# Two-layer trunk with top-k attention, retention heads and gated output projection

A Trainium2 kernel in Tile, and a series of changes to it. Each change is traced through the code, then its result is given.

The kernel runs two layers over 512 tokens and 2048 channels: modulated normalisation, an input projection, sparse softmax attention with a position bias, decayed retention, gating and an output projection with a residual. Float32 operands are split into an F32R high part and its remainder, so that one product becomes three matmuls summed in PSUM. Projection chunks stream from HBM, and task generators for rotary tables, bias tables, retention and attention are interleaved between them, kept in step by `flags`. Tiles share tagged slots: 28 for `g`, two for `mw`, four for `px`, and one for each `A` and `HP` tag. The tile framework derives the semaphores from each tile's access history, and a tile takes its slot at its first write.

## The inputs

The reference program's inputs, by name, type and shape:

~~~text
x: float32 [1, 512, 2048]
c: float32 [1, 2048]
positions: int32 [1, 512]
rel_bias: float32 [32, 8]
norm_gain: float32 [2, 2048]
w_mod: float32 [2, 2048, 6144]
b_mod: float32 [2, 6144]
w_in: float32 [2, 2048, 7504]
q_norm_gain: float32 [2, 128]
k_norm_gain: float32 [2, 128]
ret_norm_gain: float32 [2, 1024]
w_out: float32 [2, 2048, 2048]
~~~

## The kernel

This version passes the check below. Parts that the changes do not touch are left out, as marked.

~~~python
import math
from collections import deque
from contextlib import ExitStack
import numpy as np
import concourse.bass as bass
import concourse.tile as tile
from concourse import mybir
from concourse._compat import with_exitstack
F32 = mybir.dt.float32
F32R = mybir.dt.float32r
BF = mybir.dt.bfloat16
I32 = mybir.dt.int32
AF = mybir.ActivationFunctionType
OP = mybir.AluOpType
PSUM = bass.MemoryType.PSUM
DRAM = bass.MemoryType.DRAM
AX = mybir.AxisListType
P = 128
T = 512
NB = T // P
D = 2048
KT = D // P
DEPTH = 2
HA = 8
HB = 8
N_IN = 7504
QA, KA, VA, GA, QI, KI, WI, QB, KB, VB, GB = (
    0, 1024, 1152, 1280, 2304, 3328, 3392, 3408, 4432, 5456, 6480)
EPS = 1e-6
NEG = -1e30
REPL = -3e38
TOPK = 128
TI = T - TOPK
GBUFS = 28
QC = 256
W12, W11, W22, S3, S1, S2, S4 = range(7)
SEVEN = [("P1", W11, "B11"), ("P6", S2, "T2"), ("P7", S3, "T3"), ("P5", S1, "T1"),
         ("P2", W12, "B21"), ("P4", W22, "T4"), ("P3", S4, "B22")]
BUD = 4.0
MWBUFS = 2
MODN = [{"QA": 0.5, "GA": 1.0, "GB": 1.5, "OUT": 1.65}, {"QK": 0.5, "GA": 1.0}]
DEBUG = False
PLAN = [("S", 0, 0), ("E", 0, 0, 2, 0), ("S", 0, 1), ("E", 0, 0, 2, 1), ("E", 1, 0, 2),
# ... lines 44 to 46 left out
NE = 8
EARLY = [max(it[3] for it in PLAN if it[0] == "E" and it[1] == i) for i in range(NE)]
LATER = (0, 1, 2, 3, 6, 7)
FREE = (2, 3, 4)
RMOD = 4.0
RBIAS, KBIAS = 6.0, 3
REST = [(0, 2, k) for k in range(16)] + [(1, q, k) for k in range(16) for q in (0, 1)] + [(1, 2, k) for k in range(16)]
HVA = 2
M0AHEAD = 4
MX0 = 2
WA, WS, WL = 24, 4, 8
C_ID, C_C, C_CAUS, C_INV, C_THR, C_BLK, C_ONE, C_END = 0, 128, 144, 272, 273, 274, 278, 279
C_BM, C_NG, C_RG, C_QG, C_KG, C_RB, C_RS, C_TOP, C_ALL = (
    C_END + n for n in (0, 96, 128, 144, 146, 148, 156, 164, 165))
def shape_constants():
# ... lines 62 to 69 left out
    for k in range(1, 16):
        thr.append(float(math.ceil(16.0 * 2.0 ** (3.0 * k / 16.0) - 1e-9)))
    cst[:, C_THR] = -np.tile((np.array(thr, np.float64) - 0.5).astype(np.float32), 4)
    for t in range(4):
# ... lines 74 to 82 left out
def laid_out(host):
    cst, dec = shape_constants()
    prm = np.zeros((P, C_ALL - C_END), np.float32)
    def put(c0, rows):
        prm[:, c0 - C_END:c0 - C_END + rows.shape[0]] = rows.T
# ... lines 88 to 94 left out
    put(C_RB, np.tile(rel, (4, 1)).T)
    put(C_RS, np.tile(np.concatenate([np.zeros_like(rel[:1]), rel[:31]]), (4, 1)).T)
    put(C_TOP, np.tile(rel[31], 16)[None])
# ... lines 98 to 113 left out
def hybrid_trunk(ctx, tc, xt, positions, wmod, w_in, w_out, cst_d, dec_d, out):
    nc = tc.nc
    arena = ctx.enter_context(tc.tile_pool(name="arena", bufs=1))
    ring = ctx.enter_context(tc.tile_pool(name="ring", bufs=3))
    gen = ctx.enter_context(tc.tile_pool(name="gen", bufs=GBUFS))
    small = ctx.enter_context(tc.tile_pool(name="small", bufs=1))
    psum = ctx.enter_context(tc.tile_pool(name="psum", bufs=4, space=PSUM))
    dram = ctx.enter_context(tc.tile_pool(name="dram", bufs=1, space=DRAM))
# ... lines 122 to 129 left out
    def G(name, dt=F32):
        return gen.tile([P, T], dt, name=name, tag="g")
    def gen_mw(name, dt=F32):
        return gen.tile([P, D], dt, name=name, tag="mw", bufs=MWBUFS)
    def MW():
        return gen_mw("mw")
    def PX(name):
        return psum.tile([P, T], F32, name=name, tag="px")
    def A(i, name, dt=F32):
        return arena.tile([P, T], dt, name=name, tag=f"A{i}")
    def sm(name, n, tag=None, bufs=1, dt=F32):
        return small.tile([P, n], dt, name=name, tag=tag or name, bufs=bufs)
    def f(a):
        return a.bitcast(F32)
    def transposed(o, i, idn):
        nc.tensor.transpose(o, i, idn)
    cst = sm("cst", C_ALL)
    posi = gen.tile([P, T], I32, name="posi", tag="g")
# ... lines 148 to 155 left out
    xs_d = [xt.rearrange("(k p) t -> k p t", p=P), dram.tile([KT, P, T], F32, name="xs1")]
    bias_d = dram.tile([NB, P, HA, T], F32, name="bias_d")
# ... lines 158 to 160 left out
    def bm(l, o, n):
        return cst[:, C_BM + 3 * KT * l + o:C_BM + 3 * KT * l + o + n]
    def ng(l, o, n):
        return cst[:, C_NG + KT * l + o:C_NG + KT * l + o + n]
    MD = [sm(f"md{l}", 3 * KT) for l in range(DEPTH)]
    MB = [sm(f"mb{l}", 3 * KT) for l in range(DEPTH)]
# ... lines 167 to 171 left out
    def mod_col(l, q, k):
        n = 2 * k + q if q < 2 else 2 * KT + k
        return MD[l][:, n:n + 1]
    tasks = deque()
    flags = set()
    def spawn(g):
        tasks.append(g)
    def fill(budget):
# ... lines 180 to 204 left out
    def seven_load(t, g, ch):
        w, col = g.W, g.cols[0][0]
        row = 2 * ch * P * D + col
        for o, at, gap in ((0, QC, P * D - QC), (2 * QC, 0, P * D + QC)):
            dma(t[:, o:o + 2 * QC].rearrange("p (b c) -> p b c", c=QC),
                bass.AP(tensor=w.tensor, offset=w.offset + row + at, ap=[[D, P], [gap, 2], [1, QC]]))
    def seven_hi(i):
# ... lines 212 to 214 left out
        h = ring.tile([P, 1024], F32R, name="wh", tag="wh")
# ... lines 216 to 228 left out
    def seven_lo(i):
        h, s, pieces = whl[i]
        lo = ring.tile([P, 1024], F32R, name="wl", tag="wl")
# ... lines 232 to 234 left out
        def part(q):
            if q < 3:
                return h[:, q * QC:(q + 1) * QC], lo[:, q * QC:(q + 1) * QC]
            c0 = (q - 3) * QC
            sh, sl, c = next(p for p in pieces if p[2].start <= c0 < p[2].stop)
            o = c0 - c.start
            return sh[:, o:o + QC], sl[:, o:o + QC]
        whl[i] = h, lo, part
    def load_chunk(i):
        g, ch = stream[i]
        t = G("wf") if i in FREE else ring.tile([P, 1024], F32, name="wf", tag="wf")
# ... lines 246 to 256 left out
    def split_hi(i):
# ... lines 258 to 262 left out
        h = G("wh", F32R) if i in FREE else ring.tile([P, 1024], F32R, name="wh", tag="wh")
        act(h[:, :n], wf[i][:, :n], AF.Copy)
        whl[i] = h
    def split_lo(i):
# ... lines 267 to 271 left out
        lo = G("wl", F32R) if i in FREE else ring.tile([P, 1024], F32R, name="wl", tag="wl")
        tt(lo[:, :n], wf.pop(i)[:, :n], f(whl[i][:, :n]), op=OP.subtract)
        whl[i] = (whl[i], lo)
    def ahead(nd, ns, nh=0):
        while st["dma"] < min(nd, len(stream)):
            load_chunk(st["dma"])
            st["dma"] += 1
        while st["hi"] < min(max(ns, nh), len(stream)):
            split_hi(st["hi"])
            st["hi"] += 1
            if st["split"] < ns:
                split_lo(st["split"])
                st["split"] += 1
        while st["split"] < min(ns, len(stream)):
            split_lo(st["split"])
            st["split"] += 1
# ... lines 288 to 310 left out
    def chunk_mm(i, only=None, late=None):
        g, ch = stream[i]
        if g.ps is None:
            g.ps = [psum.tile([P, T], F32, name=f"pj{n}", tag=g.pool) for n in range(g.nt)]
# ... lines 315 to 350 left out
    def mod_end(l, a, n):
        tt(MD[l][:, a:a + n], MD[l][:, a:a + n], MB[l][:, a:a + n], op=OP.add)
# ... lines 353 to 356 left out
    def mod0_loads(lim=None):
        while m0["load"] < len(steps0):
# ... lines 359 to 363 left out
            if lo == 0:
# ... lines 365 to 372 left out
                else:
                    m0_tile[b] = arena.tile([P, D], F32, name="mw0", tag=f"HP{k[1]}")
# ... lines 375 to 390 left out
        def load(j, lo):
            if j < len(REST):
                if lo == 0:
                    tiles[j] = MW()
                dma(tiles[j][:, lo:lo + D // 2], wmod[2 * KT + j][:, lo:lo + D // 2])
# ... lines 396 to 408 left out
    HP = {}
    def HLT(k, name):
        if k % 2 == 0:
            HP[k // 2] = arena.tile([P, 4 * T], F32R, name=name, tag=f"HP{k // 2}")
        o = 2 * T * (k % 2)
        t = HP[k // 2][:, o:o + 2 * T]
        return t[:, :T], t[:, T:]
# ... lines 416 to 426 left out
    def put_y(k, yt):
        hh, hl = HLT(k, "y")
        act(hh, yt, AF.Copy)
        tt(hl, yt, f(hh), op=OP.subtract)
        Hh[k], Hl[k] = hh, hl
    YT = {}
    def put_seven(p, y0, y1):
        a, b = slice(0, QC), slice(QC, 2 * QC)
        hp = arena.tile([P, 4 * T], F32R, name="y", tag=f"HP{p}")
# ... lines 436 to 457 left out
    def hact(k):
        return Hh[k], Hl[k]
    def add_sq(ssq, xt, k):
        if k == 0:
            act(ssq, xt, AF.Square)
        else:
            q = G("sq")
            act(q, xt, AF.Square)
            tt(ssq, ssq, q, op=OP.add)
    wz = sm("wz", P, dt=BF)
    nc.vector.memset(wz, 0.0)
    def warm(n):
        if n:
            ps = PX("pw")
            for _ in range(n):
                mm(ps[:, :P], wz, wz, start=True, stop=True)
    HALF = (slice(0, T // 2), slice(T // 2, T))
    def rstd_col(pss, n, then=None, tag="px"):
# ... lines 476 to 482 left out
        for c in HALF:
            pb = psum.tile([P, T], F32, name="prb", tag=tag)[:, c]
# ... lines 485 to 488 left out
    def copy_rstd():
        state["rstd"] = G("rstd")
        for c, pb in zip(HALF, state.pop("prb")):
            act(state["rstd"][:, c], pb, AF.Copy)
    X = {}
    state = {}
    def load_x(k):
        X[k] = A(k, "xT")
        dma(X[k], xs_d[0][k])
    def row_sums(ps, q, col):
        for j in range(NB):
            mm(ps[:, col + j:col + j + 1], q[:, j * P:(j + 1) * P], ones, start=True, stop=True)
        return col + NB
    def bcast_c(i):
        ps = PX("pc")
        for j in range(4):
            n = 4 * i + j
            mm(ps[:, j * P:(j + 1) * P], cs[:, n:n + 1].to_broadcast([P, P]), ident, start=True, stop=True)
        return ps
    def make_xr(k):
        if "prb" in state:
            for c, pb in zip(HALF, state["prb"]):
                tt(X[k][:, c], X[k][:, c], pb, op=OP.mult)
        else:
            tt(X[k], X[k], state["rstd"], op=OP.mult)
        return X[k]
    def make_h0(k, xr):
        hv = G("hv") if k < HVA else xr
        hh, hl = HLT(k, "h")
        act(hh, xr, AF.Identity, bias=mod_col(0, 0, k), scale=mod_col(0, 1, k))
        if k < HVA:
            ts(hv, xr, mod_col(0, 1, k), mod_col(0, 0, k), op0=OP.mult, op1=OP.add)
        else:
            act(hv, xr, AF.Identity, bias=mod_col(0, 0, k), scale=mod_col(0, 1, k))
        yield
        tt(hl, hv, f(hh), op=OP.subtract)
        Hh[k], Hl[k] = hh, hl
        yield
    def start():
        rot, bias = rot_tables(), bias_tables()
        for k in range(KT):
            load_x(k)
        dma(posi, bass.AP(tensor=positions.tensor, offset=positions.offset, ap=[[0, P], [1, T]]))
        mod0_loads(4)
        ahead(2, 0)
# ... lines 534 to 536 left out
        act(cs, cst[:, C_C:C_C + KT], AF.Silu)
        act(sm("dummy", 1), cs[:, :1], AF.Sqrt, bias=eps, scale=0.0)
        bias_parts()
        pc = [bcast_c(i) for i in range(4)]
        def put_c(i):
            v = cb[:, i * T:(i + 1) * T]
            if i % 2:
                nc.vector.tensor_copy(v, pc[i])
            else:
                act(v, pc[i], AF.Copy)
        put_c(1)
        put_c(3)
        ind, pend = {}, []
        def get_ind(u):
            ind[u] = indicators(*UNITS[u], list(ind_tiles()), [0])
        def begin(u):
            pend.append(unit_mm(*UNITS[u], ind[u]))
        def flush(n=0):
            while len(pend) > n:
                unit_end(*pend.pop(0))
        pss = psum.tile([P, T], F32, name="prs", tag="pj")
        ssq, col = G("ssq"), 0
        for k in range(KT):
# ... lines 560 to 563 left out
            if k % 3 == 0 and 0 < k < KT - 1:
                col = row_sums(pss, q, col)
                warm(WS if k < 12 else WL)
            elif k:
                tt(ssq, ssq, q, op=OP.add)
        col = row_sums(pss, ssq, col)
        act(onesr, ident, AF.Copy, bias=1.0, scale=0.0)
        mod0_add()
        rstd_col(pss, col, None, "pj")
        mod0_add()
        pos_tables()
# ... lines 575 to 581 left out
        ahead(3, 2)
        get_ind(1)
        flush()
        st.update(have=0, t=RMOD, tb=0.0, done=0)
        hgen, xr = {}, {}
        def add_later():
            t, t2 = later.popleft()
            tt(t, t, t2, op=OP.add)
        def get_xr(k):
            if k < KT and k not in xr:
                xr[k] = make_xr(k)
        def mod_step():
            if m0["add"] < len(steps0):
                b, lo, hi = steps0[m0["add"]]
                if b % 2 and hi == D:
                    get_xr(b // 2)
                k, end, size = mod0_add()
            else:
                end, size = False, 1
            for j in list(hgen):
                next(hgen.pop(j))
                st["have"] = j + 1
            if end:
                hgen[k] = make_h0(k, xr.pop(k))
                next(hgen[k])
                if k == 1:
                    next(hgen.pop(k))
                    st["have"] = k + 1
            return size
        st["have"] = 1
        ahead(7, 2)
        late, after = [], None
        for i, only, kend, cost in WORK:
            while st["have"] < kend:
                if DEBUG:
                    print("forced", i, st["have"], kend)
                mod_step()
            if kend == 2 and len(ind) == NEU:
                flags.add("early")
                ahead(5, 4)
                for u in range(1, NEU):
                    begin(u)
                    flush(1)
                flush()
                ind.clear()
            end = only is None or only == stream[i][0].kper - 1
            ahead(max(st["done"] + 3, i + 1), max(st["done"] + 1, i + 1))
            chunk_mm(i, only, late)
            st["done"] += end
            ns = st["done"] + 1 if end else 0
            ahead(0, 0, st["done"] + 2 if end else 0)
            st["t"] += cost
            unit = False
            if st["have"] >= KBIAS:
                if "pos" not in flags:
                    flags.add("pos")
                    next(bias)
                    for l in range(DEPTH):
                        ts(gqk[l], cst[:, C_QG + l:C_QG + l + 1], cst[:, C_KG + l:C_KG + l + 1], P ** -0.5,
                           op0=OP.mult, op1=OP.mult)
                st["tb"] += cost
                unit = st["tb"] >= RBIAS
                st["tb"] -= RBIAS * unit
            if unit:
                next(bias)
            ahead(ns + 3, ns)
            while st["t"] >= RMOD:
                st["t"] -= RMOD * mod_step()
            if m0["add"] == len(steps0) and not hgen and later:
                add_later()
            for ev, n, ps in late:
                ev(n, ps)
            late.clear()
            while stores and st["have"] > 1:
                stores.popleft()()
            if unit:
                next(bias)
        while later:
            add_later()
        X.clear()
        st["i"] = NS
        while stores:
            stores.popleft()()
        def bias_rest():
            while ("idx", 0) not in flags:
                yield 0.0, False
            flags.discard("hold")
            yield from bias_tables()
        flags.add("hold")
        for _ in bias:
            pass
        spawn(rot)
        spawn(bias_rest())
    def pre_l1(ch):
        for k in (2 * ch + 4, 2 * ch + 5):
            if 6 <= k < KT:
                make_h(1, k, X[k], state["rstd"])
        if ch == 7:
            X.clear()
    hp = {}
    def make_hh(k, hf):
        c = HALF[hf]
        if not hf:
            hp[k] = G("u")
            Hh[k], Hl[k] = HLT(k, "h")
        u = hp[k] if not hf else hp.pop(k)
        stt(u[:, c], X[k][:, c], mod_col(1, 1, k), state["prb"][hf], op0=OP.mult, op1=OP.mult)
        act(Hh[k][:, c], u[:, c], AF.Identity, bias=mod_col(1, 0, k))
        stt(Hl[k][:, c], u[:, c], mod_col(1, 0, k), f(Hh[k][:, c]), op0=OP.add, op1=OP.subtract)
    def s_halves(i):
        g = stream[i][0]
        w = [whl.pop(i + d) for d in range(3)]
        g.ps = [psum.tile([P, T], F32, name=f"pj{n}", tag=g.pool) for n in range(g.nt)]
        for hf in range(2):
            for d in range(3):
                for k in (2 * d, 2 * d + 1):
                    if hf or d:
                        make_hh(k, hf)
                for n in (2 * hf, 2 * hf + 1):
                    for kk in range(2):
# ... lines 702 to 709 left out
    later = deque()
    def rot_tables():
        pos = tab["pos"]
        ang, n, r = G("ang"), G("nn"), G("rr")
        ts(ang, pos, cst[:, C_INV:C_INV + 1], None, op0=OP.mult)
        magic = 12582912.0
        ts(n, ang, 1.0 / (2 * math.pi), magic, op0=OP.mult, op1=OP.add)
        ts(n, n, magic, None, op0=OP.subtract)
        c1 = 6.28125
        c2 = float(np.float32(2 * math.pi - c1))
        c2 = float(np.frombuffer((np.frombuffer(np.float32(c2).tobytes(), np.uint32) & np.uint32(0xFFFFF000)).tobytes(), np.float32)[0])
        c3 = 2 * math.pi - c1 - c2
        stt(r, n, -c1, ang, op0=OP.mult, op1=OP.add)
        yield 2.0, False
        stt(r, n, -c2, r, op0=OP.mult, op1=OP.add)
        stt(r, n, -c3, r, op0=OP.mult, op1=OP.add)
        lim = 3.1415925
        ts(ang, r, lim, -lim, op0=OP.min, op1=OP.max)
        sin = sm("sin", T)
        cos = sm("cos", T)
        act(sin[0:64], ang[0:64], AF.Sin, scale=-1.0)
        act(sin[64:128], ang[64:128], AF.Sin)
        yield 1.5, False
        ts(r, r, math.pi / 2, None, op0=OP.add)
        ts(n, r, math.pi, -2 * math.pi, op0=OP.is_gt, op1=OP.mult)
        tt(r, r, n, op=OP.add)
        ts(r, r, lim, -lim, op0=OP.min, op1=OP.max)
        act(cos, r, AF.Sin)
        tab["sin"], tab["cos"] = sin, cos
        flags.add("rot")
        yield 1.8, False
# ... lines 741 to 749 left out
    def bias_parts():
# ... lines 751 to 759 left out
        for i in range(3):
# ... lines 761 to 764 left out
            parts.append(b)
        tab.update(top=top, parts=parts)
    UNITS = [(3, (0,)), (3, (1,))]
    NEU = len(UNITS)
    UNITS += [(j, tuple(range(q, q + n))) for j, n in ((0, 4), (1, 2), (2, 1), (3, 1)) for q in range(0, 8, n)
              if (j, (q,)) not in UNITS]
    def ind_tiles(tile_=None):
        for i in range(2):
            t = gen.tile([P, 2 * T], BF, name="ind", tag="g") if tile_ is None else tile_[:, 2 * T * i:2 * T * (i + 1)]
            for u in range(2):
                yield t[:, u * T:(u + 1) * T]
    def indicators(j, qs, ind, ms):
        w = P * (j + 1)
        for m in ms:
            for tau, v in enumerate(ind):
                col = 32 * j + 4 * qs[m] + tau
                act(v[:, m * w:(m + 1) * w], tab["pos"][:, :w], AF.Sign, bias=tab["pt"][:, col:col + 1], scale=-1.0)
        return ind
    def unit_mm(j, qs, ind):
        w = P * (j + 1) * len(qs)
        ps = PX("pb")
        for i in range(3):
            for tau in (3, 0, 1, 2):
                mm(ps[32 * tau:32 * tau + 32, :w], tab["parts"][i], ind[tau][:, :w],
                   start=i == 0, stop=i == 2, tile_position=(0, 32 * tau))
        return j, qs, ps
    def unit_end(j, qs, ps):
        w = P * (j + 1)
        bt = G("bt")
        act(bt[:, :w * len(qs)], ps[:, :w * len(qs)], AF.Identity, bias=tab["top"])
        def store(m, q):
            (dma if st["i"] else nc.gpsimd.dma_start)(out=bias_d[j].rearrange("(q r) h s -> q (r h) s", q=8)[q][:, :w],
                                                      in_=bt[:, m * w:(m + 1) * w])
        for m, q in enumerate(qs):
            stores.append(lambda m=m, q=q: store(m, q))
    todo = deque(UNITS[NEU:])
    def bias_tables():
        def take(n):
            units = [todo.popleft() for _ in range(min(n, len(todo)))]
            t = gen.tile([P, 8 * T], BF, name="ind", tag="mw", bufs=MWBUFS) if n > 1 and units else None
            return [(j, qs, indicators(j, qs, list(ind_tiles(t and t[:, 4 * T * m:4 * T * (m + 1)])), range(len(qs))))
                    for m, (j, qs) in enumerate(units)]
        ready, made, ind = None, 0, None
        def piece():
            nonlocal ready, made, ind
            if not todo or "hold" in flags and not made:
                return
            j, qs = todo[0]
            ind = ind if made else list(ind_tiles())
            indicators(j, qs, ind, [made])
            made += 1
            if made == len(qs):
                todo.popleft()
                ready, made = (j, qs, ind), 0
        early = not st["i"]
        if early:
            piece()
        yield 0.0, False
        while early and (ready or made or todo and "hold" not in flags):
            now, ready = ready, None
            piece()
            done = now and unit_mm(*now)
            yield 0.0, False
            if done:
                unit_end(*done)
            while st["i"] and stores:
                stores.popleft()()
            yield 0.0, False
        nxt = [] if early else take(1)
        while nxt:
            now, nxt = nxt, []
            for u in [unit_mm(*u) for u in reversed(now)]:
                unit_end(*u)
            while stores:
                stores.popleft()()
            nxt = take(2)
            yield 0.0, False
        if not todo:
            flags.add("bias")
    def layer(l):
        W_in, W_out = w_in[l], w_out[l]
        first = l == 0
        L = {}
        def evac_s(j, ps):
            if j == 0:
                L["VH"], L["VL"] = G("vah", F32R), G("val", F32R)
                L["KT"], L["KI2"] = G("ktok"), G("ki2")
                L["WI"] = sm("wi", NB * 16, bufs=1)
                L["ssk"] = sm("ssk", NB)
            s = slice(j * P, (j + 1) * P)
            act(L["KT"][:, s], ps[:, 0:P], AF.Copy)
            act(L["VH"][:, s], ps[:, P:2 * P], AF.Copy)
            nc.vector.tensor_copy(L["KI2"][:, j * P:j * P + 64], ps[:, 256:320])
            tt(L["VL"][:, s], ps[:, P:2 * P], f(L["VH"][:, s]), op=OP.subtract)
            nc.vector.tensor_copy(L["WI"][:, j * 16:(j + 1) * 16], ps[:, 320:336])
            nc.vector.tensor_copy(L["KI2"][:, j * P + 64:(j + 1) * P], L["KI2"][:, j * P:j * P + 64])
            if j == NB - 1:
                spawn(s_task())
        def s_task():
            ki2, kt, ssk = L["KI2"], L["KT"], L["ssk"]
# ... lines 865 to 895 left out
        SAB = {}
        def evac_qi(base):
            def ev(n, ps):
                nt = base + n
                sa = A(2 * nt, "sa", F32R)[:, :TI]
                sb = A(2 * nt + 1, "sb", F32R)[:, :TI]
                ps = ps[:, :TI]
                act(sa[0:64], ps[0:64], AF.Copy)
                act(sb[64:128], ps[64:128], AF.Copy)
                tt(sa[64:128], ps[0:64], f(sa[0:64]), op=OP.subtract)
                tt(sb[0:64], ps[64:128], f(sb[64:128]), op=OP.subtract)
                SAB[nt] = (sa, sb)
                spawn(idx_task(nt))
# ... lines 909 to 948 left out
        def evac_vb(half):
            def ev(j, ps):
                m = sm("vm", 4, bufs=2 * NB)
                t = G("vc")
                for n in range(4):
                    act(t[:, n * P:(n + 1) * P], ps[:, n * P:(n + 1) * P], AF.Copy, accum_out=m[:, n:n + 1])
                ts(m, m, -1.0 / P, None, op0=OP.mult)
                vc[half, j] = t, m
            return ev
        def evac_qk(g):
            got = {}
            def ev(n, ps):
                if n == 0 and first:
                    need("rot")
                if n == 0 and g == 0:
                    need(("idx", l))
                b = A(2 * n, "rb_")
                t = A(8 + 2 * g + n, "ra_") if 2 * g + n < 8 else G("ra_")
                act(b[0:64], ps[64:128], AF.Copy)
                act(b[64:128], ps[0:64], AF.Copy)
                tt(t, ps, tab["cos"], op=OP.mult)
                got[n] = (b, t)
                if n == 3:
                    spawn(rot_task(g, got))
            return ev
        def rot_task(g, got):
            hl = {}
            for n in (0, 2, 1, 3):
# ... lines 977 to 986 left out
                if n == 3:
                    spawn(ret_task(2 * g + 1, hl[1], hl[3]))
                yield 1.8, n in (0, 1)
        def ret_task(h, q, k):
            (qh, ql), (kh, kl) = q, k
            while h > 0 and ("sc", l, h - 1) not in flags:
                yield 0.0, False
            dk, dk2 = G("dec"), G("dec2")
            dma(dk, dec_d[h][:, :T])
            dma(dk2, dec_d[h][:, T:])
            vh, vl = G("vh", F32R), G("vl", F32R)
            o = (h % 4) * P
            for j in range(NB):
                v, m = vc[h // 4, j]
                v, m = v[:, o:o + P], m[:, h % 4:h % 4 + 1]
                act(vh[:, j * P:(j + 1) * P], v, AF.Identity, bias=m)
                stt(vl[:, j * P:(j + 1) * P], v, m, f(vh[:, j * P:(j + 1) * P]), op0=OP.add, op1=OP.subtract)
            yield 0.8, True
            S = {}
            def scores(ps, o, j, c0):
                n = T - c0
                kb = slice(j * P, (j + 1) * P)
                dst = ps[:, o:o + n]
                mm(dst, kh[:, kb], qh[:, c0:], start=True, stop=False)
                mm(dst, kh[:, kb], ql[:, c0:], start=False, stop=False)
                mm(dst, kl[:, kb], qh[:, c0:], start=False, stop=True)
            def split(ps, d, width, more=0):
                s, sh, sl = G("s"), G("sh", F32R), G("sl", F32R)
                w = width + more
                tt(s[:, :w], ps[:, :w], d[:, :w], op=OP.mult)
                if more:
                    tt(s[:, width - more:width], s[:, width - more:width], s[:, width:w], op=OP.add)
                act(sh[:, :width], s[:, :width], AF.Copy)
                tt(sl[:, :width], s[:, :width], f(sh[:, :width]), op=OP.subtract)
                return sh, sl
            ps = PX("psc")
            scores(ps, 0, 0, 0)
            a = split(ps, dk, T)
            S[0] = (a, 0)
            ps = PX("psc")
            scores(ps, 0, 1, P)
            a = split(ps, dk, 384)
            S[1] = (a, 0)
            qx = sm("qx", 2 * P, tag="pair", dt=F32R)
            act(qx[:, :P], f(qh[:, T - P:]), AF.Copy)
            act(qx[:, P:], f(ql[:, T - P:]), AF.Copy)
            yield 2.2, False
            ps = PX("psc")
            scores(ps, 0, 2, 2 * P)
            mm(ps[:, 2 * P:], kh[:, 3 * P:], qx, start=True, stop=False)
            mm(ps[:, 2 * P:3 * P], kl[:, 3 * P:], qx[:, :P], start=False, stop=True)
            a = split(ps, dk2, 3 * P, P)
            S[2], S[3] = (a, 0), (a, 256)
            flags.add(("sc", l, h))
            yield 1.1, False
            ps = PX("pret")
            for j in range(NB):
                (sh, sl), o = S[j]
                n = T - j * P
                vb = slice(j * P, (j + 1) * P)
                dst = ps[:, T - n:]
                mm(dst, vh[:, vb], sh[:, o:o + n], start=j == 0, stop=False)
                mm(dst, vh[:, vb], sl[:, o:o + n], start=False, stop=False)
                mm(dst, vl[:, vb], sh[:, o:o + n], start=False, stop=j == NB - 1)
            sq = G("rsq")
            act(sq, ps, AF.Square)
# ... lines 1053 to 1059 left out
            ps = PX("pvar")
            mm(ps, onesr, sqh, start=True, stop=False)
            mm(ps, onesr, sql, start=False, stop=True)
            act(sq, ps, AF.Sqrt, bias=eps, scale=1.0 / P)
            r = G("rinv")
            nc.vector.reciprocal(r, sq)
            yield 4.3, False
            stt(y, y, cst[:, C_RG + HB * l + h:C_RG + HB * l + h + 1], r, op0=OP.mult, op1=OP.mult)
            Y[8 + h] = y
            flags.add(("ret", l, h))
            yield 0.6, False
        Y = {}
        def evac_qa(g):
            got = {}
            def ev(j, ps):
                if j == 0:
                    need(("sc", l, HB - 1))
                    got["ss"] = sm("ssq4", 4 * NB, bufs=2)
                q = got[j] = G("qtok")
                act(q, ps, AF.Copy)
                scr = G("qsq")
                for n in range(4):
                    act(scr[:, :P], ps[:, n * P:(n + 1) * P], AF.Square,
                        accum_out=got["ss"][:, 4 * j + n:4 * j + n + 1])
                if j == NB - 1:
                    spawn(rq_task(g, got))
            return ev
        def rq_task(g, got):
            rq = got["ss"]
            act(rq, rq, AF.Sqrt, bias=eps, scale=1.0 / P)
            nc.vector.reciprocal(rq, rq)
            if g == 0:
                L["KX"] = sm("kx", 2 * P, tag="pair", dt=F32R)
                act(L["KX"][:, :P], f(L["KH"][:, :P]), AF.Copy)
                act(L["KX"][:, P:], f(L["KL"][:, :P]), AF.Copy)
            for j in range(NB):
                q3 = got[j].rearrange("p (h d) -> p h d", d=P)
                tt(q3, q3, rq[:, 4 * j:4 * j + 4].unsqueeze(2).to_broadcast([P, 4, P]), op=OP.mult)
            yield 2.4, False
            while ("mask", l) not in flags or "bias" not in flags:
                yield 0.0, False
            for n in range(4):
                h = 4 * g + n
                ps = PX("pqt")
                for j in range(NB):
                    transposed(ps[:, j * P:(j + 1) * P], got[j][:, n * P:(n + 1) * P], ident)
                qh = A(h, "qh", F32R)
                ql = A(4 + n, "ql", F32R) if g == 0 else G("ql", F32R)
                act(qh, ps, AF.Copy)
                tt(ql, ps, f(qh), op=OP.subtract)
                spawn(att_task(h, qh, ql))
                if n == 3:
                    got.clear()
                yield 0.6, n % 2 == 0
        pairs = {}
        def att_task(h, qh, ql):
            bt = {}
            for key, js in (("a", (0, 1)), ("b", (2,)), ("c", (3,))):
                t = G("bias")
                o = 0
                for j in js:
                    w = P * (j + 1)
                    dma(t[:, o:o + w], bias_d[j][:, h, :w])
                    bt[j] = (t, o)
                    o += w
            yield 0.0, False
            while h > 0 and ("att1", l, h - 1) not in flags:
                yield 0.0, False
            Lt = {}
            def logits(ps, o, j):
                w = P * (j + 1)
                qb = slice(j * P, (j + 1) * P)
                dst = ps[:, o:o + w]
                if j == 0:
                    mm(ps[:, o:o + 2 * P], qh[:, qb], L["KX"], start=True, stop=False)
                    mm(dst, ql[:, qb], L["KX"][:, :P], start=False, stop=True)
                    return
                mm(dst, qh[:, qb], L["KH"][:, :w], start=True, stop=False)
                mm(dst, qh[:, qb], L["KL"][:, :w], start=False, stop=False)
                mm(dst, ql[:, qb], L["KH"][:, :w], start=False, stop=True)
            def soft(j, ps, o):
                t, bo = bt[j]
                w = P * (j + 1)
                v = t[:, bo:bo + w]
                mx, su = sm("mx", 1, bufs=6), sm("su", 1, bufs=6)
                tt(v, ps[:, o:o + w], v, op=OP.add)
                if j == 0:
                    tt(v, ps[:, o + P:o + 2 * P], v, op=OP.add)
                nc.vector.tensor_tensor_reduce(v, v, L["mask"][j][:, :w], scale=1.0, scalar=-3e38,
                                               op0=OP.add, op1=OP.max, accum_out=mx)
                ts(mx, mx, -1.0, None, op0=OP.mult)
                act(v, v, AF.Exp, bias=mx, accum_out=su)
                nc.vector.reciprocal(su, su)
                Lt[j] = (v, su)
            ps = PX("plg")
# ... lines 1155 to 1164 left out
            soft(3, ps, 0)
            flags.add(("att1", l, h))
            for j in range(NB):
                v, su = Lt[j]
# ... lines 1169 to 1174 left out
            PT = {}
# ... lines 1176 to 1206 left out
        def evac_g(base):
            def ev(n, ps):
                k = base + n
                need(("att", l, k) if k < 8 else ("ret", l, k - 8))
                s = G("silu")
                act(s, ps, AF.Silu)
                tt(Y[k], Y[k], s, op=OP.mult)
            return ev
        def post_seven(ch):
            for p in (ch - 1,) if 0 < ch < 7 else (6, 7) if ch == 7 else ():
                put_seven(p, Y.pop(2 * p), Y.pop(2 * p + 1))
        def seven_chunk(i):
            g, ch = stream[i]
            if g.ps is None:
                g.ps = {}
                for n, (prod, _, _) in enumerate(SEVEN):
                    t = psum.tile([P, T], F32, name="p7", tag="px" if n < 4 else "pj")
                    own = g.end and prod == "P3"
                    u = psum.tile([P, T], F32, name="p7", tag="pj") if own else t
# ... lines 1226 to 1249 left out
        def xs_of(d, g, i, t):
            k = 4 * g.idx + 2 * i
            return d[k:k + 2, :, t * QC:(t + 1) * QC].rearrange("k p c -> p k c")
        def halves(v):
            return v.rearrange("p (k c) -> p k c", c=QC)
        outv = out.rearrange("(k p) t -> k p t", p=P)
        def pre_seven(g):
            def pre(ch):
                if ch == g.nch - 3:
                    for i, t in ((0, 0), (0, 1), (1, 0), (1, 1)) if g.end else ((0, 1),):
                        res[i, t] = G("xr")
                        dma(halves(res[i, t]), xs_of(xs_d[l], g, i, t))
            return pre
        def gated(g, i, v, o=None):
            for m in range(2):
                c = slice(m * QC, (m + 1) * QC)
                act((v if o is None else o)[:, c], v[:, c], AF.Copy, scale=mod_col(l, 2, 4 * g.idx + 2 * i + m))
# ... lines 1267 to 1274 left out
        def seven_base(g, prod, i, t, v, o=None):
            gated(g, i, v, o)
            r = res.pop((i, t))
            (nc.gpsimd.tensor_tensor if g.end and prod in ("P3", "P4") else tt)(r, r, v if o is None else o, op=OP.add)
            g.fin[prod] = i, t, r
        def seven_fin(g, prod, m):
            i, t, r = g.fin[prod]
            c = slice(m * QC, (m + 1) * QC)
            k = 4 * g.idx + 2 * i + m
            stt(r[:, c], g.ps[prod][1][m], mod_col(l, 2, k), r[:, c], op0=OP.mult, op1=OP.add)
            (adma if m and g.end else dma)(outv[k][:, t * QC:(t + 1) * QC], r[:, c])
# ... lines 1286 to 1310 left out
        def post_last(ch):
            for k in (2 * ch, 2 * ch + 1) if ch < 6 else (12, 13, 14, 15) if ch == 7 else ():
                put_y(k, Y.pop(k))
        xr = {}
        ss = {}
        def pre_out(g):
            def pre(ch):
                if ch == 0:
                    for n in range(4):
                        t = G("xr")
                        dma(t, xs_d[l][4 * g + n])
                        xr[4 * g + n] = t
            return pre
        def evac_out(g):
            def ev(n, ps):
                k = 4 * g + n
                t = A(k, "xn") if first else G("xo")
                stt(t, ps, mod_col(l, 2, k), xr.pop(k), op0=OP.mult, op1=OP.add)
                if first:
                    X[k] = t
                    if k == 0:
                        ss["t"] = G("ssq")
                    if k < KT - 4:
                        add_sq(ss["t"], t, k)
                    if k == KT - 5:
                        act(sm("dummy", 1), ss["t"][:, :1], AF.Sqrt)
                    if k < KT - 4:
                        dma(xs_d[1][k], t)
                else:
                    dma(out[k * P:(k + 1) * P, :], t)
            return ev
        def out_halves(i):
            g = stream[i][0]
            w = [whl.pop(i + d) for d in range(2)]
            nh = T // 2
            state["prb"] = []
            for hf, c in enumerate(HALF):
                q = [G("sq") for _ in range(2)]
                for n in range(4):
                    k = KT - 4 + n
                    ps = psum.tile([P, T], F32, name="po", tag=("px", "pj")[hf])[:, :nh]
# ... lines 1352 to 1359 left out
                    stt(t[:, c], ps, mod_col(l, 2, k), t[:, c], op0=OP.mult, op1=OP.add)
                    v = q[n // 2][:, n % 2 * nh:(n % 2 + 1) * nh]
                    act(v, t[:, c], AF.Square)
                    if n < 2:
                        tt(ss["t"][:, c], ss["t"][:, c], v, op=OP.add)
                    if hf:
                        dma(xs_d[1][k], t)
                pss, r = PX("prs"), sm("rcol2", 2, bufs=2)
                for m, v in enumerate((ss["t"][:, c], q[1][:, :nh], q[1][:, nh:])):
                    for j in range(2):
                        mm(pss[:, 2 * m + j:2 * m + j + 1], v[:, j * P:(j + 1) * P], ones, start=True, stop=True)
                nc.vector.tensor_reduce(r, pss[:, :6].rearrange("p (k j) -> p j k", j=2), axis=AX.X, op=OP.add)
                act(r, r, AF.Sqrt, bias=eps, scale=1.0 / D)
                nc.vector.reciprocal(r, r)
                pb = PX("prb")[:, c]
                for j in range(2):
                    mm(pb[:, j * P:(j + 1) * P], r[:, j:j + 1].to_broadcast([P, P]), ident, start=True, stop=True)
                state["prb"].append(pb)
                if not hf:
                    make_hh(0, 0)
                    make_hh(1, 0)
            ss.clear()
        gs = []
        S = Group(W_in, [(KA, 256), (KI, 80)], 2, "tok", 4, hact, evac_s, pre=None if first else pre_l1, name="S")
        part = {}
        def keep(key, w):
            def ev(n, ps):
                t = G("part")[:, :w]
                act(t, ps[:, :w], AF.Copy)
                part[key, n] = t
            return ev
        def joined(keys, evac, w, base=0):
            def ev(n, ps):
                t = G("join")[:, :w]
                tt(t, ps[:, :w], part.pop(keys[n]), op=OP.add)
                evac(base + n, t)
            return ev
        if first:
            def more(key, w):
                def ev(n, ps):
                    t = part[key, n]
                    if key not in LATER:
                        tt(t, ps[:, :w], t, op=OP.add)
                        return
                    t2 = A(2 * LATER.index(key) + n, "part2")[:, :w]
                    act(t2, ps[:, :w], AF.Copy)
                    later.append((t, t2))
                return ev
            made = {}
            for it in PLAN:
                only = None
                if it[0] == "S":
                    if ("S", it[1]) not in made:
                        made["S", it[1]] = len(gs)
                        gs.append((S, it[1]))
                    ids = [made["S", it[1]]]
                    only = it[2] if len(it) > 2 else None
                else:
                    _, i, a, b = it[:4]
                    only = it[4] if len(it) > 4 else None
                    if (i, a, b) not in made:
                        cols = [(QI + 256 * i, 256)] if i < 4 else [(QB + P * (i - 4), P), (KB + P * (i - 4), P)]
                        kper = next(k for k in (4, 3, 2) if (b - a) % k == 0)
                        t0 = TOPK if i < 4 else 0
                        g = Group(W_in, cols, kper, "t", 2, hact, (more if a else keep)(i, T - t0), pool="px", name="B", kr=(a, b), t0=t0)
                        made[i, a, b] = [len(gs) + ch for ch in range(g.nch)]
                        gs += [(g, ch) for ch in range(g.nch)]
                    ids = made[i, a, b]
                for i in ids:
                    g, ch = gs[i]
# ... lines 1430 to 1473 left out
    WORK = []
# ... lines 1475 to 1486 left out
_INS = ["x", "c", "positions", "rel_bias", "norm_gain", "w_mod", "b_mod", "w_in",
        "q_norm_gain", "k_norm_gain", "ret_norm_gain", "w_out"]
def kernel(**inputs):
# ... lines 1490 to 1493 left out
    for name, a in laid_out({n: np.ascontiguousarray(inputs[n]) for n in _INS}).items():
        arrays[f"in_{name}_dram"] = a
        args.append(nc.dram_tensor(f"in_{name}_dram", a.shape, mybir.dt.from_np(a.dtype),
                                   kind="ExternalInput").ap())
    args.append(nc.dram_tensor("out_0_dram", (D, T), F32, kind="ExternalOutput").ap())
# ... lines 1499 to 1503 left out
~~~

## The check

Each version is built for the chip and then run in the instruction-level simulator with its race detector on. The run must end, and the outputs must be finite and agree with the reference within bounds. A version can fail by a data race (a PSUM bank conflict among them), a semaphore race, a deadlock, NaN or inf, wrong values, a read of memory that it has not written, or a refusal by the build. The simulator fills memory that was never written with NaN and refuses most reads of bytes that still belong to an earlier tile. Tile gives a tile its slot at its first write; tiles of one tag take their slots in the order in which the code first writes them, while other ready work may be reordered; a deadlock over slots is found when the kernel is built.

## Change 1, to the kernel above

~~~diff
--- before.py
+++ after.py
@@ -1143,8 +1143,6 @@
                 v = t[:, bo:bo + w]
                 mx, su = sm("mx", 1, bufs=6), sm("su", 1, bufs=6)
                 tt(v, ps[:, o:o + w], v, op=OP.add)
-                if j == 0:
-                    tt(v, ps[:, o + P:o + 2 * P], v, op=OP.add)
                 nc.vector.tensor_tensor_reduce(v, v, L["mask"][j][:, :w], scale=1.0, scalar=-3e38,
                                                op0=OP.add, op1=OP.max, accum_out=mx)
                 ts(mx, mx, -1.0, None, op0=OP.mult)
@@ -1367,7 +1365,7 @@
                 pss, r = PX("prs"), sm("rcol2", 2, bufs=2)
                 for m, v in enumerate((ss["t"][:, c], q[1][:, :nh], q[1][:, nh:])):
                     for j in range(2):
-                        mm(pss[:, 2 * m + j:2 * m + j + 1], v[:, j * P:(j + 1) * P], ones, start=True, stop=True)
+                        mm(pss[:, 2 * m + j:2 * m + j + 1], v[:, j * P:(j + 1) * P], ones[:, :1], start=True, stop=True)
                 nc.vector.tensor_reduce(r, pss[:, :6].rearrange("p (k j) -> p j k", j=2), axis=AX.X, op=OP.add)
                 act(r, r, AF.Sqrt, bias=eps, scale=1.0 / D)
                 nc.vector.reciprocal(r, r)
@@ -1398,12 +1396,7 @@
             def more(key, w):
                 def ev(n, ps):
                     t = part[key, n]
-                    if key not in LATER:
-                        tt(t, ps[:, :w], t, op=OP.add)
-                        return
-                    t2 = A(2 * LATER.index(key) + n, "part2")[:, :w]
-                    act(t2, ps[:, :w], AF.Copy)
-                    later.append((t, t2))
+                    tt(t, ps[:, :w], t, op=OP.add)
                 return ev
             made = {}
             for it in PLAN:
~~~

The change drops the second add for j == 0 in soft, makes more add every partial straight from PSUM instead of queuing part2 copies, and slices ones to one column. Two things are to be checked: whether soft's logits for j == 0 agree within bounds without ps[:, o + P:o + 2 * P], and whether each part[key, n] has all its additions before joined reads it.

For `j == 0`, `logits` multiplies `qh` by `L["KX"]`, which is `KH[:, :P]` followed by `KL[:, :P]`, and then adds `ql` times `KH` into the first 128 columns. `ps[:, o:o + P]` therefore holds both query parts against the high keys, and `ps[:, o + P:o + 2 * P]` holds only `qh` times the low part of the keys. Leaving that out costs precision of F32R rounding size in the logits of 128 queries. Within that layer no selection can flip, because the index queries are separate products that start at `t0 = TOPK`; the next layer sees a change of rounding size in its input.

`keep` writes `part[key, n]`, and each `more` callback now issues `tt(t, ps[:, :w], t, op=OP.add)` at once. Only `ps` is in PSUM, which respects the limit of one PSUM tensor input in the Trainium skill's page "PSUM — Partial Sum Buffer". The deferred additions were drained by the end of `start`, so each of them is now issued earlier than before and still precedes `joined`. `later` stays empty, and both its uses test for that. `ones` already fills one-column outputs in `row_sums`, so `ones[:, :1]` is the same operand.

Verdict: it passes the check.

Result: the version passed the check.

## Change 2, to the kernel above

~~~diff
--- before.py
+++ after.py
@@ -1042,7 +1042,7 @@
             ps = PX("pret")
             for j in range(NB):
                 (sh, sl), o = S[j]
-                n = T - j * P
+                n = max(T - j * P, 256)
                 vb = slice(j * P, (j + 1) * P)
                 dst = ps[:, T - n:]
                 mm(dst, vh[:, vb], sh[:, o:o + n], start=j == 0, stop=False)
@@ -1088,10 +1088,6 @@
             rq = got["ss"]
             act(rq, rq, AF.Sqrt, bias=eps, scale=1.0 / P)
             nc.vector.reciprocal(rq, rq)
-            if g == 0:
-                L["KX"] = sm("kx", 2 * P, tag="pair", dt=F32R)
-                act(L["KX"][:, :P], f(L["KH"][:, :P]), AF.Copy)
-                act(L["KX"][:, P:], f(L["KL"][:, :P]), AF.Copy)
             for j in range(NB):
                 q3 = got[j].rearrange("p (h d) -> p h d", d=P)
                 tt(q3, q3, rq[:, 4 * j:4 * j + 4].unsqueeze(2).to_broadcast([P, 4, P]), op=OP.mult)
@@ -1127,13 +1123,9 @@
                 yield 0.0, False
             Lt = {}
             def logits(ps, o, j):
-                w = P * (j + 1)
+                w = max(P * (j + 1), 256)
                 qb = slice(j * P, (j + 1) * P)
                 dst = ps[:, o:o + w]
-                if j == 0:
-                    mm(ps[:, o:o + 2 * P], qh[:, qb], L["KX"], start=True, stop=False)
-                    mm(dst, ql[:, qb], L["KX"][:, :P], start=False, stop=True)
-                    return
                 mm(dst, qh[:, qb], L["KH"][:, :w], start=True, stop=False)
                 mm(dst, qh[:, qb], L["KL"][:, :w], start=False, stop=False)
                 mm(dst, ql[:, qb], L["KH"][:, :w], start=False, stop=True)
~~~

The change widens the narrow ret_task and attention-logit matmuls to 256 columns and removes L["KX"]. Two things are to be checked: whether sh[:, o:o + n] and sl[:, o:o + n] for j = 3 are fully written and match the query columns of ps[:, T - n:], and whether ps[:, o + P:o + 2 * P], which soft adds for j == 0, holds only a correction to those same logits.

The last score tile comes from `a = split(ps, dk2, 3 * P, P)`, so `width` is 384 and `w` is 512. The product `s` is written over 512 columns, but `sh` and `sl` are written only over `[:, :384]`. `S[3]` is `(a, 256)`, and for `j == 3` the new `n` is `max(128, 256)`, which is 256. The matmuls therefore read `sh[:, 256:512]` and `sl[:, 256:512]`. Columns 384 to 511 were never written in these tiles, and their slot of tag `g` still carries an earlier tile's bytes, so the read of `sh` is refused. The alignment is wrong too: `sh[:, 256:384]` belongs to queries 384 to 511, while `dst` now starts at column 256.

For `j == 0`, `logits` now computes full logits for keys 0 to 255. `ps[:, o + P:o + 2 * P]` then holds the logits of keys 128 to 255, and `soft` still adds them to those of keys 0 to 127. That is a second fault, but it only makes values wrong, which a comparison after the run would show; the refused read in `ret_task` stops the run before that.

Verdict: it reads memory that it has not written, or goes out of bounds.

Result: the version read memory that it had not written, or went out of bounds.

~~~text
RuntimeError: Attempt to read data for sbuf tensor sh_3659 (id: 540) accessed memory that's potentially conflicting with
  - s_3620 (line 131, id: 527)
~~~

## Change 3, on top of change 1

~~~diff
--- before.py
+++ after.py
@@ -49,7 +49,7 @@
 LATER = (0, 1, 2, 3, 6, 7)
 FREE = (2, 3, 4)
 RMOD = 4.0
-RBIAS, KBIAS = 6.0, 3
+KBIAS = 3
 REST = [(0, 2, k) for k in range(16)] + [(1, q, k) for k in range(16) for q in (0, 1)] + [(1, 2, k) for k in range(16)]
 HVA = 2
 M0AHEAD = 4
@@ -525,7 +525,7 @@
         Hh[k], Hl[k] = hh, hl
         yield
     def start():
-        rot, bias = rot_tables(), bias_tables()
+        rot = rot_tables()
         for k in range(KT):
             load_x(k)
         dma(posi, bass.AP(tensor=positions.tensor, offset=positions.offset, ap=[[0, P], [1, T]]))
@@ -582,7 +582,7 @@
         ahead(3, 2)
         get_ind(1)
         flush()
-        st.update(have=0, t=RMOD, tb=0.0, done=0)
+        st.update(have=0, t=RMOD, done=0)
         hgen, xr = {}, {}
         def add_later():
             t, t2 = later.popleft()
@@ -631,19 +631,12 @@
             ns = st["done"] + 1 if end else 0
             ahead(0, 0, st["done"] + 2 if end else 0)
             st["t"] += cost
-            unit = False
             if st["have"] >= KBIAS:
                 if "pos" not in flags:
                     flags.add("pos")
-                    next(bias)
                     for l in range(DEPTH):
                         ts(gqk[l], cst[:, C_QG + l:C_QG + l + 1], cst[:, C_KG + l:C_KG + l + 1], P ** -0.5,
                            op0=OP.mult, op1=OP.mult)
-                st["tb"] += cost
-                unit = st["tb"] >= RBIAS
-                st["tb"] -= RBIAS * unit
-            if unit:
-                next(bias)
             ahead(ns + 3, ns)
             while st["t"] >= RMOD:
                 st["t"] -= RMOD * mod_step()
@@ -654,24 +647,14 @@
             late.clear()
             while stores and st["have"] > 1:
                 stores.popleft()()
-            if unit:
-                next(bias)
         while later:
             add_later()
         X.clear()
         st["i"] = NS
         while stores:
             stores.popleft()()
-        def bias_rest():
-            while ("idx", 0) not in flags:
-                yield 0.0, False
-            flags.discard("hold")
-            yield from bias_tables()
-        flags.add("hold")
-        for _ in bias:
-            pass
         spawn(rot)
-        spawn(bias_rest())
+        spawn(bias_tables())
     def pre_l1(ch):
         for k in (2 * ch + 4, 2 * ch + 5):
             if 6 <= k < KT:
@@ -788,59 +771,35 @@
                 mm(ps[32 * tau:32 * tau + 32, :w], tab["parts"][i], ind[tau][:, :w],
                    start=i == 0, stop=i == 2, tile_position=(0, 32 * tau))
         return j, qs, ps
-    def unit_end(j, qs, ps):
+    def unit_end(j, qs, ps, bt=None):
         w = P * (j + 1)
-        bt = G("bt")
+        bt = G("bt") if bt is None else bt
         act(bt[:, :w * len(qs)], ps[:, :w * len(qs)], AF.Identity, bias=tab["top"])
         def store(m, q):
-            (dma if st["i"] else nc.gpsimd.dma_start)(out=bias_d[j].rearrange("(q r) h s -> q (r h) s", q=8)[q][:, :w],
+            nc.gpsimd.dma_start(out=bias_d[j].rearrange("(q r) h s -> q (r h) s", q=8)[q][:, :w],
                                                       in_=bt[:, m * w:(m + 1) * w])
         for m, q in enumerate(qs):
             stores.append(lambda m=m, q=q: store(m, q))
     todo = deque(UNITS[NEU:])
     def bias_tables():
-        def take(n):
-            units = [todo.popleft() for _ in range(min(n, len(todo)))]
-            t = gen.tile([P, 8 * T], BF, name="ind", tag="mw", bufs=MWBUFS) if n > 1 and units else None
-            return [(j, qs, indicators(j, qs, list(ind_tiles(t and t[:, 4 * T * m:4 * T * (m + 1)])), range(len(qs))))
-                    for m, (j, qs) in enumerate(units)]
-        ready, made, ind = None, 0, None
-        def piece():
-            nonlocal ready, made, ind
-            if not todo or "hold" in flags and not made:
-                return
-            j, qs = todo[0]
-            ind = ind if made else list(ind_tiles())
-            indicators(j, qs, ind, [made])
-            made += 1
-            if made == len(qs):
-                todo.popleft()
-                ready, made = (j, qs, ind), 0
-        early = not st["i"]
-        if early:
-            piece()
-        yield 0.0, False
-        while early and (ready or made or todo and "hold" not in flags):
-            now, ready = ready, None
-            piece()
-            done = now and unit_mm(*now)
+        while ("idx", 0) not in flags:
             yield 0.0, False
-            if done:
-                unit_end(*done)
-            while st["i"] and stores:
-                stores.popleft()()
-            yield 0.0, False
-        nxt = [] if early else take(1)
-        while nxt:
-            now, nxt = nxt, []
-            for u in [unit_mm(*u) for u in reversed(now)]:
-                unit_end(*u)
+        while todo:
+            pair = [todo.popleft() for _ in range(min(2, len(todo)))]
+            t = gen.tile([P, 8 * T], BF, name="ind", tag="mw", bufs=MWBUFS)
+            made = []
+            for m, (j, qs) in enumerate(pair):
+                ind = list(ind_tiles(t[:, 4 * T * m:4 * T * (m + 1)]))
+                for n in range(len(qs)):
+                    indicators(j, qs, ind, [n])
+                    yield 0.0, False
+                made.append((j, qs, ind))
+            bt = gen_mw("bt")
+            for m, u in enumerate([unit_mm(*u) for u in reversed(made)]):
+                unit_end(*u, bt[:, m * T:(m + 1) * T])
             while stores:
                 stores.popleft()()
-            nxt = take(2)
-            yield 0.0, False
-        if not todo:
-            flags.add("bias")
+        flags.add("bias")
     def layer(l):
         W_in, W_out = w_in[l], w_out[l]
         first = l == 0
~~~

The change moves the remaining bias tables into one task after ("idx", 0), puts each pair's results in a shared mw tile bt, and issues all bias stores from nc.gpsimd. Two things are to be checked: whether t and bt can take the MWBUFS slots among the MW() loads without a cycle, and whether every bias_d row is stored before att_task loads it.

A pair now takes slots of two tags only: `px` for two `PX("pb")` tiles, and `mw` for `t` and `bt`, each 8192 bytes per partition. The widest unit is 512 columns, so offsets 0 and `T` fit in `bt`. A `pb` tile is emptied into `bt` and needs no slot of `g`, so a `pret` waiting for `px` gets one even when retention has filled `g`. In `mw`, `MW()` tiles apart, the first writes come in the order `t`, `bt`, `t`, `bt`, so no later `t` can take a slot before the `bt` that empties an earlier pair. `bt` may coexist with its own `t`; the previous `bt` is freed by stores popped directly after its two `unit_end` calls. `MW()` tiles hold `wmod` rows loaded by `dma`, and no instruction that uses them names a bias tile, though the gate copies in `mod_add` stand in Pool's queue behind the bias stores issued before them.

`UNITS[NEU:]` has 2 + 4 + 8 + 6 = 20 units, ten full pairs, covering 30 blocks `(j, q)`; the two units handled in `start` make 32, four times eight. `flags.add("bias")` follows the last store, and `rq_task` waits for it before spawning `att_task`. `bias_d` is a tracked tile, so each load also waits for its stores to complete.

Verdict: it passes the check.

Result: the version passed the check.

## Change 4, to the kernel above

~~~diff
--- before.py
+++ after.py
@@ -1010,12 +1010,9 @@
                 mm(dst, kh[:, kb], qh[:, c0:], start=True, stop=False)
                 mm(dst, kh[:, kb], ql[:, c0:], start=False, stop=False)
                 mm(dst, kl[:, kb], qh[:, c0:], start=False, stop=True)
-            def split(ps, d, width, more=0):
+            def split(ps, d, width):
                 s, sh, sl = G("s"), G("sh", F32R), G("sl", F32R)
-                w = width + more
-                tt(s[:, :w], ps[:, :w], d[:, :w], op=OP.mult)
-                if more:
-                    tt(s[:, width - more:width], s[:, width - more:width], s[:, width:w], op=OP.add)
+                tt(s[:, :width], ps[:, :width], d[:, :width], op=OP.mult)
                 act(sh[:, :width], s[:, :width], AF.Copy)
                 tt(sl[:, :width], s[:, :width], f(sh[:, :width]), op=OP.subtract)
                 return sh, sl
@@ -1027,15 +1024,11 @@
             scores(ps, 0, 1, P)
             a = split(ps, dk, 384)
             S[1] = (a, 0)
-            qx = sm("qx", 2 * P, tag="pair", dt=F32R)
-            act(qx[:, :P], f(qh[:, T - P:]), AF.Copy)
-            act(qx[:, P:], f(ql[:, T - P:]), AF.Copy)
             yield 2.2, False
             ps = PX("psc")
             scores(ps, 0, 2, 2 * P)
-            mm(ps[:, 2 * P:], kh[:, 3 * P:], qx, start=True, stop=False)
-            mm(ps[:, 2 * P:3 * P], kl[:, 3 * P:], qx[:, :P], start=False, stop=True)
-            a = split(ps, dk2, 3 * P, P)
+            scores(ps, 256, 3, 2 * P)
+            a = split(ps, dk2, T)
             S[2], S[3] = (a, 0), (a, 256)
             flags.add(("sc", l, h))
             yield 1.1, False
~~~

The change computes the fourth key block's retention scores with a plain 256-column scores call and one full-width split, removing qx and the folding add. Two things are to be checked: whether S[3] = (a, 256), read with n = T - j * P, starts at the scores for query columns 384 to 511, and whether dk2[:, 256:512] holds the decay for the columns that scores now writes there.

`scores(ps, 256, 3, 2 * P)` has `c0 = 256`, so `n` is 256 and `dst` is `ps[:, 256:512]`. Its moving operands are `qh[:, 256:]` and `ql[:, 256:]`. Columns 256 to 383 of the tile are therefore queries 256 to 383 against keys 384 to 511, and queries 384 to 511 land in columns 384 to 511. The `pret` loop keeps `n = T - j * P`, which is 128 for `j == 3`. It reads `sh[:, 256:384]` and accumulates into `ps[:, 384:]`. Queries 384 to 511 thus receive the scores of queries 256 to 383, and the right ones are never read.

In the kernel above, `qx` is `qh[:, T - P:]` followed by the same columns of `ql`. Both 128-column ranges of `dk2[:, 256:512]` multiply parts of one score block and are then added, so both hold the decay of queries 384 to 511 on keys 384 to 511. Nothing there masks columns 256 to 383 for queries that lie before those keys. The misplaced scores pass with full diagonal weights into `pret`, and the last 128 tokens come out wrong by far more than rounding.

Verdict: it gives wrong values.

Result: the version gave wrong values.

~~~text
output 0 (1, 512, 2048): relative error 4.833e-01 (under 2e-2 is asked for); farthest at (0, 490, 532): 23.90625 for -28.091991424560547
~~~
